# A change to a kernel

A Trainium2 kernel in Tile for eight cores. Each change is traced through the code before it is run; then its result is given, and at the end why.

## The inputs

From the reference program:

~~~python
D_MODEL = 2048
BATCH = 1
SEQ = 256
DEPTH = 1
CTX_LEN = 256
GRID_W = 64
D_CONV = D_MODEL // 2
CONV_WIDTH = 31
CONV_PAD = (CONV_WIDTH - 1) // 2
D_HGRN = D_MODEL // 2
HGRN_HEAD_DIM = 128
HGRN_HEADS = D_HGRN // HGRN_HEAD_DIM
HGRN_CHUNK = 64
D_FF = 4 * D_MODEL
N_MOD = 6
EPS = 1e-6
D_IN = 5 * D_HGRN + 2 * D_CONV + 2 * D_MODEL
kernel_name = 'hybrid_conformer_hgrn2_diffusion_block'
_drawn_inputs = setup_float32
def setup_float32(seed: int = 0) -> dict:
    key = jax.random.key(0)
    ks = jax.random.split(key, 24)
    f32 = jnp.float32
    def nrm(k, shape, scale):
        return jax.random.normal(k, shape, f32) * scale
    def gain(k, shape):
        return 1.0 + 0.05 * jax.random.normal(k, shape, f32)
    return {
        'x': nrm(ks[0], (BATCH, SEQ, D_MODEL), 1.0),
        'c': nrm(ks[1], (BATCH, D_MODEL), 1.0),
        'ctx': nrm(ks[2], (BATCH, CTX_LEN, D_MODEL), 1.0),
        'c_ctx': nrm(ks[3], (D_MODEL,), 1.0),
        'w_mod': nrm(ks[4], (DEPTH, D_MODEL, N_MOD * D_MODEL), 0.5 * D_MODEL ** -0.5),
        'b_mod': nrm(ks[5], (DEPTH, N_MOD * D_MODEL), 0.02),
        'norm_pre_mix': gain(ks[6], (DEPTH, D_MODEL)),
        'norm_post_mix': gain(ks[7], (DEPTH, D_MODEL)),
        'norm_pre_mlp': gain(ks[8], (DEPTH, D_MODEL)),
        'norm_post_mlp': gain(ks[9], (DEPTH, D_MODEL)),
        'w_in': nrm(ks[10], (DEPTH, D_MODEL, D_IN), D_MODEL ** -0.5),
        'conv_dw_w': nrm(ks[11], (DEPTH, CONV_WIDTH, D_CONV), CONV_WIDTH ** -0.5),
        'conv_dw_b': nrm(ks[12], (DEPTH, D_CONV), 0.02),
        'conv_ln_g': gain(ks[13], (DEPTH, D_CONV)),
        'conv_ln_b': nrm(ks[14], (DEPTH, D_CONV), 0.02),
        'conv_pw_w': nrm(ks[15], (DEPTH, D_CONV, D_MODEL), D_CONV ** -0.5),
        'hgrn_lb_logits': nrm(ks[16], (2, DEPTH + 1, D_HGRN), 0.5),
        'hgrn_norm_g': gain(ks[17], (DEPTH, D_HGRN)),
        'hgrn_out_w': nrm(ks[18], (DEPTH, D_HGRN, D_MODEL), D_HGRN ** -0.5),
        'w_out': nrm(ks[19], (DEPTH, D_MODEL, D_MODEL), D_MODEL ** -0.5),
        'mlp_w1': nrm(ks[20], (DEPTH, D_MODEL, D_FF), D_MODEL ** -0.5),
        'mlp_w2': nrm(ks[21], (DEPTH, D_FF, D_MODEL), D_FF ** -0.5),
    }
def setup_float32(seed=0):
    import zlib
    import numpy as np
    out = dict(_drawn_inputs(seed))
    spreads = {}
    factors = {'ctx': 5.557,
     'c_ctx': 6.981,
     'norm_pre_mix': 3.022,
     'norm_post_mix': 3.584,
     'norm_pre_mlp': 3.554,
     'norm_post_mlp': 3.82,
     'conv_dw_b': 20.792,
     'conv_ln_g': 23.655,
     'conv_ln_b': 61.48,
     'hgrn_lb_logits': 6.371,
     'hgrn_norm_g': 5.442}
    for name, (base, spread) in spreads.items():
        noise = np.random.default_rng([zlib.crc32(name.encode()), seed]).standard_normal(out[name].shape)
        drawn = base * np.exp(spread * noise) if base else spread * noise
        out[name] = __import__('jax').numpy.asarray(drawn.astype(out[name].dtype))
    for name, factor in factors.items():
        out[name] = (out[name] * factor).astype(out[name].dtype)
    return out
def setup_inputs():
    return {k: jnp.asarray(v).astype(jnp.bfloat16) for k, v in setup_float32(0).items()}
~~~

## The kernel

This version passes the check below. Parts that the changes do not touch are left out, as marked.

~~~python
import ml_dtypes
import numpy as np
from concourse import bass, mybir
BF = mybir.dt.bfloat16
F32 = mybir.dt.float32
U16 = mybir.dt.uint16
ALU = mybir.AluOpType
AF = mybir.ActivationFunctionType
ET = mybir.EngineType
GROUPS = [list(range(8))]
EPS = 1e-6
LEVELS = (1, 2, 4, 8, 16, 32, 64)
def input_shard_spec():
    return {}
def _identity():
    return np.eye(128).astype(ml_dtypes.bfloat16)
def kernel(tc, ins, outs):
    nc = tc.nc
    with tc.manual_schedule(engines={ET.PE, ET.Activation, ET.DVE, ET.SP}):
        _body(tc, nc, ins, outs[0])
def _body(tc, nc, ins, out):
    v, s, g, pe, sp = nc.vector, nc.scalar, nc.gpsimd, nc.tensor, nc.sync
# ... lines 23 to 29 left out
    ):
        def ps(name, shape=(128, 512), dt=F32, tag="p"):
            return pp.tile(list(shape), dt, name=name, tag=tag, **({} if tag == "p" else {"bufs": 1}))
        KB = 1024
        place = {}
        def region(start, *names):
            at = start
            for nm, size in names:
                place[nm] = at
                at += size
# ... lines 40 to 53 left out
        def sb(name, shape, dt=F32, **kw):
            if name in place:
                return wp.tile(list(shape), dt, name=name, offset=place[name])
            return ap.tile(list(shape), dt, name=name, **kw)
        def gather(dst, src, stream, sems=1):
            with tc.collective(replica_groups=GROUPS, shared_outs=[dst[:]], sems=sems, stream=stream) as cc:
                inc = cc.remote_dma_broadcast_einops(dst[:], src, remote_sem=cc.sems[0], repeat="R p f -> S p R f")
                cc.wait_inc(cc.sems[0], inc, acquire=[dst[:]])
        ra = sb("ra", [32, 128], BF)
        s.dma_start(out=ra[0:16, :], in_=ins["c"][0, :].rearrange("(a b) -> a b", b=128))
        s.dma_start(out=ra[16:32, :], in_=ins["c_ctx"][:].rearrange("(a b) -> a b", b=128))
        ident = sb("ident", [128, 128], BF)
        s.dma_start(out=ident[:], in_=eye[:, :])
        stacked = sb("stacked", [128, 64], BF)
        mk = sb("mk", [128, 8, 128], BF)
        sel = sb("sel", [128, 2, 32], BF)
        samef = sb("samef", [128, 128])
        xr = wp.tile([128, 4, 2048], BF, name="xr", offset=0)
        wm1 = wp.tile([128, 16, 512], BF, name="wm1", offset=16 * KB)
        wi = {}
        off = 32 * KB
        for nm, wdt in (("ff", 128), ("fb", 128), ("q", 128), ("i", 128), ("cg", 128), ("cv", 128), ("g", 128),
                        ("gc", 256), ("gh", 256)):
            wi[nm] = wp.tile([128, 16, wdt], BF, name="wi_" + nm, offset=off)
            off += 16 * wdt * 2
        wm2 = wp.tile([128, 16, 768], BF, name="wm2", offset=76 * KB)
        wm3 = wp.tile([128, 16, 256], BF, name="wm3", offset=100 * KB)
        wpw = wp.tile([128, 8, 256], BF, name="wpw", offset=108 * KB)
        wo = wp.tile([128, 8, 256], BF, name="wo", offset=112 * KB)
        wout = wp.tile([128, 2, 2048], BF, name="wout", offset=116 * KB)
        sync = mybir.DependencyInfo(mybir.DependencyClass.Sync, mybir.DependencyReason.DATA)
        chain = []
        def load(out_, in_, after=None, lag=None):
            d = sp.dma_start(out=out_, in_=in_).ins
            if after is not None:
                tc.add_manual_dep(d, after.name, sync)
            if lag is not None:
                tc.add_manual_dep(d, chain[-lag].name, sync)
            chain.append(d)
        def load_k(out_, in_, parts, between=0, after=None, **kw):
            step = out_.shape[1] // parts
            for n in range(parts):
                load(out_[:, n * step:(n + 1) * step, :], in_[:, n * step:(n + 1) * step, :],
                     after=after if n == 0 else None, **kw)
                if between:
                    fill(between)
        for t in range(2):
            load(xr[:, t, :], x[0, t * 128:t * 128 + 128, :])
        pid = sp.partition_id()
        def wmod_cols(chunk):
            return w_mod[0, :, bass.ds(pid * 256 + chunk * 2048, 256)].rearrange("(k p) n -> p k n", p=128)
        offs = {"i": 0, "ff": 1024, "fb": 2048, "q": 3072, "g": 4096}
        def load_wi(nm, parts=2, **kw):
            t = wi[nm]
            if nm in offs:
                load_k(t, w_in[0, :, bass.ds(pid * 128 + offs[nm], 128)].rearrange("(k p) n -> p k n", p=128), parts, **kw)
            elif nm in ("cv", "cg"):
                base = 5120 if nm == "cv" else 6144
                for h in range(2):
                    load(t[:, :, h * 64:(h + 1) * 64],
                         w_in[0, :, bass.ds(pid * 64 + base + h * 512, 64)].rearrange("(k p) n -> p k n", p=128),
                         lag=kw["lag"])
            else:
                base = 7168 if nm == "gc" else 9216
                load_k(t, w_in[0, :, bass.ds(pid * 256 + base, 256)].rearrange("(k p) n -> p k n", p=128), parts, **kw)
        rbm = sb("rbm", [4, 128], BF)
        rbn = sb("rbn", [16, 128], BF)
        rowed = lambda ap_: ap_.rearrange("(a b) -> a b", b=128)
        def load_mod_rows(dst, h):
            sp.dma_start(out=dst, in_=rowed(ins["b_mod"][0, bass.ds(pid * 256 + h * 2048, 256)]))
        def load_gain_rows(dst, nm):
            sp.dma_start(out=dst, in_=rowed(ins[nm][0, bass.ds(pid * 256, 256)]))
        load_mod_rows(rbm[0:2, :], 0)
        load_mod_rows(rbm[2:4, :], 1)
        load_gain_rows(rbn[0:2, :], "norm_pre_mix")
        for h in range(2):
            for kh in range(2):
                load(wm1[:, kh * 8:kh * 8 + 8, h * 256:(h + 1) * 256], wmod_cols(h)[:, kh * 8:kh * 8 + 8, :])
        rb = sb("rb", [28, 128], BF)
        v.memset(rb[:], 0.0)
        cw = ins["conv_dw_w"]
        hh, hv = bass.ds(pid * 64, 64), bass.ds(pid * 64 + 512, 64)
        small = [lambda: sp.dma_start(out=rb[23:27, :],
                                      in_=ins["hgrn_lb_logits"][:, :, bass.ds(pid * 128, 128)].rearrange("a b n -> (a b) n")),
                 lambda: sp.dma_start(out=rb[0:16, 0:64], in_=cw[0, 0:31:2, hh]),
                 lambda: sp.dma_start(out=rb[0:15, 64:128], in_=cw[0, 1:31:2, hh]),
                 lambda: sp.dma_start(out=rb[16:20, 64:128], in_=cw[0, 12:19:2, hv]),
                 lambda: sp.dma_start(out=rb[16:19, 0:64], in_=cw[0, 13:18:2, hv])]
        for n, nm in enumerate(("conv_dw_b", "conv_ln_g", "conv_ln_b")):
            small.append(lambda n=n, nm=nm: sp.dma_start(out=rb[20 + n:21 + n, 0:64], in_=ins[nm][0:1, hh]))
            small.append(lambda n=n, nm=nm: sp.dma_start(out=rb[20 + n:21 + n, 64:128], in_=ins[nm][0:1, hv]))
        small.append(lambda: sp.dma_start(out=rb[27:28, :], in_=ins["hgrn_norm_g"][0:1, bass.ds(pid * 128, 128)]))
        for h in range(4):
            small.append(lambda h=h: load_mod_rows(rbn[2 + 2 * h:4 + 2 * h, :], 2 + h))
        for n, nm in enumerate(("norm_post_mix", "norm_pre_mlp", "norm_post_mlp")):
            small.append(lambda n=n, nm=nm: load_gain_rows(rbn[10 + 2 * n:12 + 2 * n, :], nm))
        xo = sb("xo", [128, 2, 256], BF)
        for ch in range(8):
            small.append(lambda ch=ch: sp.dma_start(
                out=xo[ch * 16:(ch + 1) * 16, :, :],
                in_=x[0].rearrange("(j t) f -> t j f", j=2)[bass.ds(pid * 16, 16), :, ch * 256:(ch + 1) * 256]))
        def fill(n):
            for _ in range(min(n, len(small))):
                small.pop(0)()
        gcw = w_in[0, :, bass.ds(pid * 256 + 7168, 256)].rearrange("(k p) n -> p k n", p=128)
        load(wi["gc"][:, 0:8, :], gcw[:, 0:8, :])
        load(wi["gc"][:, 8:12, :], gcw[:, 8:12, :])
        mhalf = sb("mhalf", [128, 2])
        v.memset(mhalf[:], -0.5)
        epst = sb("epst", [128, 1])
        v.memset(epst[:], EPS)
        g8 = sb("g8", [128, 4, 2])
        v.memset(g8[:], 1.0)
        warm = sb("warm", [128, 1])
        s.activation(warm[:], epst[:], AF.Sigmoid)
        rst = sb("rst", [128, 4])
        ssq = sb("ssq", [128, 2, 4])
        dg = sb("dg", [128, 4, 128], BF)
        junk = sb("junk", [128, 256], BF)
        sqj = sb("sqj", [128, 1024], BF)
        sqd = sb("sqd", [128, 1024], BF)
        def square_sum(t):
            v.scalar_tensor_tensor(sqd[:], xr[:, t, 0:1024], 1.0, xr[:, t, 0:1024], ALU.mult, ALU.mult,
                                   accum_out=ssq[:, 0, t:t + 1])
            s.activation(sqj[:], xr[:, t, 1024:2048], AF.Square, accum_out=ssq[:, 1, t:t + 1])
        def token_scale(w):
            sl = slice(2 * w, 2 * w + 2)
            v.tensor_tensor(rst[:, sl], ssq[:, 0, sl], ssq[:, 1, sl], ALU.add)
            v.tensor_scalar(rst[:, sl], rst[:, sl], 1.0 / 2048, EPS, ALU.mult, ALU.add)
            last = g.tensor_tensor(rst[:, sl], rst[:, sl], mhalf[:, 0:2], ALU.pow)
            for t in (2 * w, 2 * w + 1):
                v.tensor_scalar(dg[:, t, :], ident[:], rst[:, t:t + 1], None, ALU.mult)
            return last.ins
        square_sum(0)
        pc = ps("pc", (128, 32), BF)
        pe.transpose(pc[:], ra[:], ident[0:32, 0:32])
        sgc_ = sb("sgc_", [128, 32])
        s.activation(sgc_[:], pc[:], AF.Sigmoid)
        identf = sb("identf", [128, 128])
        v.tensor_copy(identf[:], ident[:])
        sct = sb("sct", [128, 16, 2], BF)
        v.tensor_tensor(sct[:].rearrange("p k w -> p w k"), pc[:].rearrange("p (w k) -> p w k", w=2),
                        sgc_[:].rearrange("p (w k) -> p w k", w=2), ALU.mult)
        prm = ps("prm", (128, 6), BF)
        pe.transpose(prm[:, 0:4], rbm[:], ident[0:4, 0:4])
        pe.transpose(prm[:, 4:6], rbn[0:2, :], ident[0:2, 0:2])
        cm1 = sb("cm1", [128, 6])
        v.tensor_copy(cm1[:], prm[:])
        pm = ps("pm", (128, 2, 2, 2))
        def mod1(h):
            for b in range(2):
                for k in range(16):
                    pe.matmul(pm[:, h, b, :], lhsT=wm1[:, k, h * 256 + b * 128:h * 256 + b * 128 + 128], rhs=sct[:, k, :],
                              start=k == 0, stop=k == 15)
        square_sum(1)
        mod1(0)
        x_scaled = token_scale(0)
        def transpose_pair(w, kp, tag="p"):
            px = ps("px", tag=tag)
            for kk in range(2):
                k = kp * 2 + kk
                for t in range(2):
                    pe.matmul(px[:, kk * 256 + t * 128:kk * 256 + (t + 1) * 128],
                              lhsT=xr[:, w * 2 + t, k * 128:(k + 1) * 128], rhs=dg[:, w * 2 + t, :], start=True, stop=True)
            return px
        v.tensor_tensor(stacked[:], ident[:, 0:64], ident[:, 64:128], ALU.add)
        v.tensor_copy(mk[:, 0, :], ident[:])
        blk = [sb(f"blk{n}", [128, 128], BF) for n in range(2)]
        same_block = ident
        for n, b in enumerate(LEVELS):
            halves = same_block[:].rearrange("p (n h b) -> p n h b", h=2, b=b)
            wider = blk[n % 2]
            shape = [128, 64 // b, 2, b]
            v.tensor_tensor(wider[:].rearrange("p (n h b) -> p n h b", h=2, b=b), halves[:, :, 0:1, :].to_broadcast(shape),
                            halves[:, :, 1:2, :].to_broadcast(shape), ALU.add)
            v.tensor_tensor(mk[:, 1 + n, :], wider[:], same_block[:], ALU.subtract)
            same_block = wider
        xp = [transpose_pair(0, kp, "p" if kp < 5 else ("Zf", "Zr")[kp - 5]) for kp in range(4)]
        mod1(1)
        m1s = sb("m1s", [128, 2, 2, 2])
        v.tensor_tensor(m1s[:].rearrange("p h b w -> p (h b) w"), pm[:].rearrange("p h b w -> p (h b) w"),
                        cm1[:, 0:4].unsqueeze(2).to_broadcast([128, 4, 2]), ALU.add)
        m1_ready = v.scalar_tensor_tensor(m1s[:, 1], m1s[:, 1], 1.0, cm1[:, 4:6].unsqueeze(2).to_broadcast([128, 2, 2]),
                                          ALU.add, ALU.mult).ins
        mcol = sb("mcol", [128, 8, 8])
        xp += [transpose_pair(0, kp, "p" if kp < 5 else ("Zf", "Zr")[kp - 5]) for kp in range(4, 7)]
        gather(mcol, m1s[:].rearrange("p h b w -> p (h b w)"), "m1", sems=16)
        mc = mcol[:].rearrange("p r (h b w) -> p r h b w", h=2, b=2)
        load(wi["gc"][:, 12:16, :], gcw[:, 12:16, :], after=m1_ready)
        for t in (2, 3):
            load(xr[:, t, :], ctx[0, t % 2 * 128:t % 2 * 128 + 128, :])
            fill(3)
        load_wi("q", lag=4, between=3)
        load_wi("ff", lag=3, between=2)
        load_wi("fb", lag=3, between=2)
        for nm in ("cg", "cv", "i", "g", "gh"):
            load_wi(nm, lag=3, between=2)
        for h in range(2):
            load(wpw[h * 64:(h + 1) * 64],
                 ins["conv_pw_w"][0, h * 512:(h + 1) * 512, bass.ds(pid * 256, 256)].rearrange("(k p) n -> p k n", p=64), lag=3)
        load(wo[:], ins["hgrn_out_w"][0, :, bass.ds(pid * 256, 256)].rearrange("(k p) n -> p k n", p=128), lag=3)
        ht = sb("ht", [128, 16, 512], BF)
        def modulate_pair(px, w, kp):
            for kk in range(2):
                k = kp * 2 + kk
                sl = ht[:, k, w * 256:(w + 1) * 256]
                src_, sc_, sh_ = px[:, kk * 256:(kk + 1) * 256], mc[:, kp, 1, kk, w:w + 1], mc[:, kp, 0, kk, w:w + 1]
                if k % 2:
                    s.activation(sl, src_, AF.Identity, scale=sc_, bias=sh_)
                else:
                    v.tensor_scalar(sl, src_, sc_, sh_, ALU.mult, ALU.add)
        xp.append(transpose_pair(0, 7))
        for kp in range(8):
            modulate_pair(xp[kp], 0, kp)
        dgc = sb("dgc", [128, 20, 64], BF)
        tok = sb("tok", [128, 16])
        uh = sb("uh", [128, 4, 94], BF)
        uv = sb("uv", [128, 11, 64], BF)
        zer = sb("zer", [128, 256])
        std = sb("std", [128, 2, 128], BF)
        with tc.issue_after(x_scaled):
            g.memset(zer[:], 0.0)
            g.memset(sel[:], 0.0)
            g.memset(std[:], 0.0)
            g.memset(uh[:], 0.0)
            g.memset(uv[:], 0.0)
        class Proj:
            def __init__(self, nm, w=0, blk=0):
                self.t, self.k, self.nm, self.w, self.blk = ps("p_" + nm), 0, nm, w, blk
            def go(self, n=16):
                for k in range(self.k, self.k + n):
                    rhs = ht[:, k, self.w * 256:(self.w + 1) * 256]
                    pe.matmul(self.t[:, 0:256], lhsT=wi[self.nm][:, k, self.blk * 128:(self.blk + 1) * 128], rhs=rhs,
                              start=k == 0, stop=k == 15)
                self.k += n
                return self.t[:, 0:256]
        gate = {nm: sb("gate_" + nm, [128, 2, 256], BF) for nm in ("gc", "gh")}
        def gates(nm, pieces):
            both = [Proj(nm, blk=b) for b in range(2)]
            for _ in range(pieces):
                for b in range(2):
                    both[b].go(16 // pieces)
            for b in range(2):
                s.activation(gate[nm][:, b, :], both[b].t[:, 0:256], AF.Sigmoid)
        square_sum(2)
        square_sum(3)
        token_scale(1)
        v.tensor_reduce(tok[:], ident[:].rearrange("p (c t) -> p t c", t=16), mybir.AxisListType.X, ALU.add)
        for h in range(2):
            v.tensor_copy(sel[:, h, h * 16:h * 16 + 16], tok[:])
# ... lines 304 to 310 left out
        pr = ps("pr", (128, 28), BF)
        pe.transpose(pr[:], rb[:], ident[0:28, 0:28])
        cols = sb("cols", [128, 28])
        v.tensor_copy(cols[:], pr[:])
# ... lines 315 to 319 left out
        s.activation(lb[:], lbd[:], AF.Sigmoid)
        v.tensor_scalar(olb[:], lb[:], -1.0, 1.0, ALU.mult, ALU.add)
        g.tensor_tensor(dgc[:], stacked[:].unsqueeze(1).to_broadcast([128, 20, 64]),
                        cols[:, 0:20].unsqueeze(2).to_broadcast([128, 20, 64]), ALU.mult)
# ... lines 324 to 329 left out
        def context_keys(d, pf):
            nm = ("ff", "fb")[d]
            sg = sb(f"sg_{nm}1", [128, 256])
            s.activation(sg[:], pf, AF.Sigmoid)
            fc = sb(f"fc{d}", [128, 256])
            ec = sb(f"ec{d}", [128, 256])
            kc = sb(f"kc{d}", [128, 256])
            src = sg[:][:, rev] if d == 0 else sg[:]
            g.tensor_scalar(fc[:], src, olb[:, d:d + 1], lb[:, d:d + 1], ALU.mult, ALU.add)
            g.tensor_scalar(kc[:], fc[:], -1.0, 1.0, ALU.mult, ALU.add)
            def finish():
                v.memset(ec[:, 0:1], 1.0)
                v.tensor_tensor_scan(ec[:, 1:256], fc[:, 0:255], zer[:, 0:255], 1.0, ALU.mult, ALU.add)
                o_ = kst[:, d, :][:, rev] if d == 0 else kst[:, d, :]
                v.scalar_tensor_tensor(o_, kc[:], 1.0, ec[:], ALU.mult, ALU.mult)
            return finish
        rev = slice(None, None, -1)
        Tf = sb("Tf", [128, 2, 256])
        Tr = sb("Tr", [128, 2, 256])
        Zf = ps("Zf", (128, 2, 256), tag="Zf")
        Zr = ps("Zr", (128, 2, 256), tag="Zr")
        for d, nm in enumerate(("ff", "fb")):
            sg = sb(f"sg_{nm}0", [128, 256])
            s.activation(sg[:], Proj(nm).go(), AF.Sigmoid)
            v.tensor_scalar(Tf[:, d, :], sg[:], olb[:, d:d + 1], lb[:, d:d + 1], ALU.mult, ALU.add)
            v.tensor_scalar(Tr[:, 1 - d, :], sg[:][:, rev], olb[:, d:d + 1], lb[:, d:d + 1], ALU.mult, ALU.add)
            zq, tq = (Zf, Tf) if d == 0 else (Zr, Tr)
            zk, tk = (Zr, Tr) if d == 0 else (Zf, Tf)
            v.scalar_tensor_tensor(zq[:, 0, :], q[:] if d == 0 else q[:][:, rev], 1.0, tq[:, 0, :], ALU.mult, ALU.mult)
            v.tensor_scalar(zk[:, 1, :], tk[:, 1, :], -1.0, 1.0, ALU.mult, ALU.add)
            if d == 0:
                context_keys(0, Proj("ff", w=1).go())()
        Ts = [(Tf, Tr)]
        for li in range(7):
            pair = []
            for z, prev in zip("fr", Ts[-1]):
                tn = sb(f"T{z}{2 << li}", [128, 2, 128 >> li])
                tv = prev[:].rearrange("p c (n h) -> p c n h", h=2)
                (g if li else v).tensor_tensor(tn[:], tv[:, :, :, 0], tv[:, :, :, 1], ALU.mult)
                pair.append(tn)
            Ts.append(tuple(pair))
        XY = [sb(f"XY{n}", [128, 2, 256], BF) for n in range(10)]
        sto = sb("sto", [128, 2, 128], BF)
        def level(li):
            B = (LEVELS + (128,))[li]
# ... lines 375 to 386 left out
        def scores(n):
            t = ps("sc", (128, 2, 128))
            for sj in range(2):
                tj = 1 - sj if n == 8 else sj
                pe.matmul(t[:, sj, :], lhsT=XY[n][:, 1, sj * 128:(sj + 1) * 128], rhs=XY[n][:, 0, tj * 128:(tj + 1) * 128],
                          start=True, stop=True)
            if n == 8:
                v.tensor_copy(sto[:], t[:])
            else:
                m = mk[:, n, :].bitcast(U16).unsqueeze(1).to_broadcast([128, 2, 128])
                v.copy_predicated(std[:], m, t[:])
        kk_ = sb("kk_", [128, 256])
        def diagonal():
            g.tensor_tensor(kk_[:], Tf[:, 0, :], Tf[:, 1, :], ALU.add)
            g.tensor_scalar(XY[0][:, 1, :], kk_[:], -1.0, 2.0, ALU.mult, ALU.add)
            g.tensor_copy(XY[0][:, 0, :], q[:])
        def conv_inputs(cvs, scg):
            g.tensor_tensor(uh[0:64, :, 15:79], cvs[0:64].rearrange("p (r c) -> p r c", c=64),
                            scg[0:64, :].rearrange("p (r c) -> p r c", c=64), ALU.mult)
            g.tensor_copy(uh[64:128, :, 14:78], uh[0:64, :, 15:79])
            g.tensor_tensor(uv[64:128, 3:7, :], cvs[64:128].rearrange("p (r c) -> p r c", c=64),
                            scg[64:128, :].rearrange("p (r c) -> p r c", c=64), ALU.mult)
            last = g.tensor_copy(uv[0:64, 2:6, :], uv[64:128, 3:7, :])
            with tc.issue_after(last.ins):
                diagonal()
        vt = sb("vt", [128, 4, 128], BF)
        class Values:
            def __init__(self, h):
                self.h, self.t = h, ps("pv", (128, 2, 128))
            def go(self, t):
                for k in range(16):
                    pe.matmul(self.t[:, t, :], lhsT=ht[:, k, (self.h * 2 + t) * 128:(self.h * 2 + t + 1) * 128],
                              rhs=wi["i"][:, k, :], start=k == 0, stop=k == 15)
            def out(self):
                s.copy(vt[:, self.h * 2:self.h * 2 + 2, :], self.t[:])
# ... lines 422 to 434 left out
        conv_inputs(cvs, scg)
        pfbc_ = Proj("fb", w=1)
        pfbc_.go(8)
        scores(3)
# ... lines 439 to 450 left out
        level(6)
        finish_b = context_keys(1, pfbc)
        scores(7)
        for k in range(8, 16):
            pe.matmul(pch[0:64, 0:256], lhsT=dgc[:, k, :], rhs=uh[:, :, 2 * k:2 * k + 64], start=False, stop=k == 15)
        for k in range(4):
            pe.matmul(pcw[64:128, 0:256], lhsT=dgc[:, 16 + k, :], rhs=uv[:, 2 * k:2 * k + 4, :], start=k == 0, stop=k == 3)
        us = sb("us", [128, 256], BF)
        level(7)
        s.activation(us[64:128], pcw[64:128, 0:256], AF.Identity, bias=cols[64:128, 20:21])
        v.tensor_scalar(us[0:64], pch[0:64, 0:256], cols[0:64, 20:21], None, ALU.add)
        s.copy(XY[9][:, 0, :], Zf[:, 0, :])
        s.copy(XY[9][:, 1, :], Zr[:, 0, :][:, rev])
        scores(8)
        va.go(1)
        put = ps("put", (128, 2, 128), BF, tag="Zf")
        bst = sb("bst", [128, 2, 6])
        for tj in range(2):
            pe.transpose(put[:, tj, :], us[:, tj * 128:(tj + 1) * 128], ident[:])
        for tj in range(2):
            b_sent = v.bn_stats(bst[:, tj, :], put[:, tj, :]).ins
        bsa = sb("bsa", [128, 8, 12])
        gather(bsa, bst[:].rearrange("p a b -> p (a b)"), "u")
        load(wm2[:, 0:4, 0:256], wmod_cols(2)[:, 0:4, :], lag=4)
        load_k(wm2[:, 4:16, 0:256], wmod_cols(2)[:, 4:16, :], 3, after=b_sent, lag=4)
        def load_wout(n, after=None):
            load(wout[:, :, n * 512:(n + 1) * 512],
                 ins["w_out"][0, bass.ds(pid * 256, 256), n * 512:(n + 1) * 512].rearrange("(k p) n -> p k n", p=128),
                 lag=4, after=after)
        for n in range(3):
            load_wout(n)
        finish_b()
        va.out()
        mv = sb("mv", [128, 2, 2])
        lrs = sb("lrs", [128, 2])
        un = sb("un", [128, 2, 128], BF)
        bsc = sb("bsc", [128, 2, 8, 6])
        v.tensor_copy(bsc[:].rearrange("p t r f -> p r t f"), bsa[:].rearrange("p r (t f) -> p r t f", t=2))
        for tj in range(2):
            v.bn_aggr(mv[:, tj, :], bsc[:, tj].rearrange("p r f -> p (r f)"))
        v.tensor_scalar(lrs[:], mv[:, :, 1], EPS, None, ALU.add)
        g.tensor_tensor(lrs[:], lrs[:], mhalf[:, 0:2], ALU.pow)
        vb = Values(1)
        vb.go(0)
        vb.go(1)
        vb.out()
        scores(0)
        pk = ps("pk", (128, 2, 2, 128), BF)
        for d in range(2):
            for t in range(2):
                pe.transpose(pk[:, d, t, :], kst[:, d, t * 128:(t + 1) * 128], ident[:])
        kt_ = sb("kt_", [128, 2, 2, 128], BF)
        s.copy(kt_[:], pk[:])
        pg_ = Proj("g")
        pg_.go(4)
        pst = ps("pst", (128, 2, 128))
        for d in range(2):
            for t in range(2):
                pe.matmul(pst[:, d, :], lhsT=kt_[:, d, t, :], rhs=vt[:, 2 + t, :], start=t == 0, stop=t == 1)
        st0 = sb("st0", [128, 2, 128], BF)
        s.copy(st0[:], pst[:])
        pg_.go(4)
        for tj in range(2):
            v.tensor_scalar(un[:, tj, :], put[:, tj, :], mv[:, tj, 0:1], lrs[:, tj:tj + 1], ALU.subtract, ALU.mult)
        pun = ps("pun", (128, 256), BF)
        for tj in range(2):
            pe.transpose(pun[:, tj * 128:(tj + 1) * 128], un[:, tj, :], ident[:])
        po = ps("po", (128, 2, 128), tag="Zr")
        for tj in range(2):
# ... lines 520 to 527 left out
        s.activation(zsg[:], pun[:], AF.Sigmoid, scale=cols[:, 21:22], bias=cols[:, 22:23])
        v.tensor_scalar(zl[:], pun[:], cols[:, 21:22], cols[:, 22:23], ALU.mult, ALU.add)
        oss = sb("oss", [128, 2])
        ors = sb("ors", [128, 2])
        on = sb("on", [128, 2, 128], BF)
        for tj in range(2):
            s.activation(junk[:, 0:128], po[:, tj, :], AF.Square, accum_out=oss[:, tj:tj + 1])
        v.tensor_scalar(ors[:], oss[:], 1.0 / 128, EPS, ALU.mult, ALU.add)
        v.scalar_tensor_tensor(zs[:], zl[:], 1.0, zsg[:], ALU.mult, ALU.mult)
        za = sb("za", [128, 8, 256], BF)
# ... lines 538 to 542 left out
        v.tensor_tensor(on[:], po[:], ors[:].unsqueeze(2).to_broadcast([128, 2, 128]), ALU.mult)
        gg = sb("gg", [128, 256])
        v.scalar_tensor_tensor(gg[:], pg, cols[:, 27:28], sgg[:], ALU.mult, ALU.mult)
        def gh_block(t, j, b, ks=range(16)):
            for k in ks:
                pe.matmul(t[:, b, :], lhsT=wi["gh"][:, k, b * 128:(b + 1) * 128], rhs=ht[:, k, j * 128:(j + 1) * 128],
                          start=k == 0, stop=k == 15)
        def gh_out(t, j):
            s.activation(gate["gh"][:, :, j * 128:(j + 1) * 128], t[:], AF.Sigmoid)
        pgh = ps("pgh", (128, 2, 128))
        gh_block(pgh, 0, 0)
        pot = ps("pot", (128, 256), BF)
        for tj in range(2):
            pe.transpose(pot[:, tj * 128:(tj + 1) * 128], on[:, tj, :], ident[:])
        os_ = sb("os_", [128, 256], BF)
        o_sent = v.tensor_tensor(os_[:], pot[:], gg[:], ALU.mult).ins
        oa = sb("oa", [128, 8, 256], BF)
        gather(oa, os_[:], "o")
        load_wout(3, after=o_sent)
        load_k(wm2[:, :, 256:512], wmod_cols(3), 4, lag=4)
        load_k(wm2[:, :, 512:768], wmod_cols(4), 4, lag=4)
        gh_block(pgh, 0, 1)
        gh_out(pgh, 0)
        w1 = wp.tile([128, 16, 1024], BF, name="w1", offset=0)
        w1_parts = [(f, k) for f in range(4) for k in range(0, 16, 4)]
        def load_w1(lo, hi, after=None):
            for f, k in w1_parts[lo:hi]:
                load(w1[:, k:k + 4, f * 256:(f + 1) * 256],
                     ins["mlp_w1"][0, k * 128:(k + 4) * 128, bass.ds(pid * 1024 + f * 256, 256)].rearrange(
                         "(k p) n -> p k n", p=128), lag=4, after=after)
                after = None
        prn = ps("prn", (128, 16), BF)
        pe.transpose(prn[:], rbn[:], ident[0:16, 0:16])
        cm = sb("cm", [128, 16])
        v.tensor_copy(cm[:], prn[:])
        v.tensor_scalar(cm[:, 6:8], prn[:, 6:8], 1.0, None, ALU.add)
        v.tensor_copy(g8[:, 0, :], cm[:, 10:12])
        v.tensor_copy(g8[:, 2:4, :], cm[:, 12:16].rearrange("p (a b) -> p a b", b=2))
        m2c = sb("m2c", [128, 4, 2])
        vec = {}
        m2_sent = []
        def mod2_columns(w, c0, n, steps={}):
            t = ps("pm2", (128, 2 * n))
            for f in range(2 * n):
                for k in range(16):
                    pe.matmul(t[:, f:f + 1], lhsT=w[:, k, f * 128:(f + 1) * 128], rhs=sct[:, k, 0:1], start=k == 0, stop=k == 15)
                if f in steps:
                    steps[f]()
            mine = m2c[:, c0:c0 + n, :]
            v.tensor_tensor(mine.rearrange("p a b -> p (a b)"), t[:], cm[:, 2 + 2 * c0:2 + 2 * (c0 + n)], ALU.add)
            m2_sent.append(v.tensor_tensor(mine, mine, g8[:, c0:c0 + n, :], ALU.mult).ins)
            every = sb(f"m2a{c0}", [128, 8, 2 * n])
            gather(every, mine.rearrange("p a b -> p (a b)"), f"m2{c0}")
            return every
        def mod2_wide(every, c0, n):
            wide = sb(f"wide{c0}", [128, 2 * n, 8, 16])
            g.tensor_copy(wide[:], every[:].rearrange("p r a -> p a r").unsqueeze(3).to_broadcast([128, 2 * n, 8, 16]))
            return wide
        def mod2_rows(wide, c0, n):
            for a in range(n):
                t = ps("pvec", (128, 256))
                for b in range(2):
                    pe.matmul(t[:, b * 128:(b + 1) * 128], lhsT=wide[:, 2 * a + b].rearrange("p r q -> p (r q)"), rhs=identf[:],
                              start=True, stop=True)
                vec[c0 + a] = sb(f"vec{c0 + a}", [128, 256])
                v.tensor_copy(vec[c0 + a][:], t[:])
        m2a = mod2_columns(wm2[:, :, 0:256], 0, 1)
        t1 = sb("t1", [128, 2, 2, 128])
        t2 = sb("t2", [128, 2, 2, 128])
        mt = sb("mt", [128, 2, 256], BF)
        def outproj(w, src, nm, j, b, dst):
            js = slice(j * 128, j * 128 + 128)
            t = ps("yo", (128, 128))
            for r in range(8):
                pe.matmul(t[:], lhsT=w[:, r, b * 128:(b + 1) * 128], rhs=src[:, r, js], start=r == 0, stop=r == 7)
            v.tensor_tensor(dst[:, j, b], t[:], gate[nm][:, b, js], ALU.mult)
        def merged(j, b):
            outproj(wo, oa, "gh", j, b, t2)
            v.tensor_tensor(mt[:, b, j * 128:j * 128 + 128], t2[:, j, b], t1[:, j, b], ALU.add)
        class Block:
            def __init__(self, lhs, w, kn, n, ys, step=None):
                self.ys, self.n = ys, n
                self.parts = 2 if n == 3 or kn == 2 or step is not None else 1
                wdt = 512 // self.parts
                self.t = []
                for h in range(self.parts):
                    if h and step is not None:
                        step()
                    t = ps("py", (128, wdt))
                    for k in range(kn):
                        pe.matmul(t[:], lhsT=lhs(k), rhs=w[:, k, n * 512 + h * wdt:n * 512 + (h + 1) * wdt],
                                  start=k == 0, stop=k == kn - 1)
                    self.t.append(t)
            def out(self, act, both=False):
                c = self.n * 512
                if both:
                    return [s.copy(self.ys[:, c + h * 256:c + h * 256 + 256], self.t[h][:]) for h in range(2)][1].ins
                if self.parts == 2:
                    s.copy(self.ys[:, c:c + 256], self.t[0][:])
                    return v.tensor_copy(self.ys[:, c + 256:c + 512], self.t[1][:]).ins
                return (s.copy if act else v.tensor_copy)(self.ys[:, c:c + 512], self.t[0][:]).ins
        def scatter(j, ys, name):
            yr = sb(f"yr{j}", [128, 2048], BF)
            with tc.collective(replica_groups=GROUPS, shared_outs=[yr[:]], sems=1, stream=f"{name}{j}") as cc:
                inc = cc.remote_dma_broadcast_einops(yr[:], ys[:], remote_sem=cc.sems[0],
                                                     rearrange="R (S q) f -> S (R q) f", sizes=dict(S=8, R=8))
                cc.wait_inc(cc.sems[0], inc, acquire=[yr[:]])
            return yr
        halves = {}
        def scatter_part(j, ys, lo, hi):
            if lo == 0:
                halves[j] = sb(f"yz{j}", [128, 2048], BF)
            yr = halves[j][:, lo:hi]
            with tc.collective(replica_groups=GROUPS, shared_outs=[yr], sems=1, stream=f"zh{j}{lo}") as cc:
                inc = cc.remote_dma_broadcast_einops(yr, ys[:, lo:hi], remote_sem=cc.sems[0],
                                                     rearrange="R (S q) f -> S (R q) f", sizes=dict(S=8, R=8))
                cc.wait_inc(cc.sems[0], inc, acquire=[yr])
            return halves[j]
        def reduce(yr):
            t = ps("pred", (128, 256))
            for c in range(4):
                for h in range(2):
                    at_ = 2 * c + h
                    pe.matmul(t[c * 32:(c + 1) * 32, :], lhsT=sel[:, h, :], rhs=yr[:, at_ * 256:(at_ + 1) * 256],
                              start=h == 0, stop=h == 1, tile_position=(0, c * 32))
            return t
        def row_std(ss, name):
            t = ps("pss", (128, 1))
            pe.matmul(t[:], lhsT=samef[:], rhs=ss[:], start=True, stop=True)
            r = sb("r" + name, [128, 1])
            s.activation(r[:], t[:], AF.Sqrt, scale=1.0 / 2048, bias=epst[:])
            return r
        def row_rstd(ss, name):
            r = row_std(ss, name)
            v.reciprocal(r[:], r[:])
            return r
        marker = sb("marker", [1, 1], BF)
        def heat(n):
            t = ps("heat", tag="Zf")
            for _ in range(n):
                pe.matmul(t[:], lhsT=ident[:], rhs=wout[:, 0, 0:512], start=True, stop=True)
        class Mid:
            def __init__(self, j, yr):
                self.j, self.yr = j, yr
            def a(self):
                j = self.j
                t = reduce(self.yr)
                self.ss = sb(f"ssa{j}", [128, 1])
                s.activation(junk[:], t[:], AF.Square, accum_out=self.ss[:])
                self.yg = sb(f"yg{j}", [128, 256])
                v.tensor_tensor(self.yg[:], t[:], vec[0][:], ALU.mult)
            def b(self):
                j = self.j
                r = row_rstd(self.ss, f"a{j}")
                self.x1 = sb(f"x1{j}", [128, 256])
                v.scalar_tensor_tensor(self.x1[:], self.yg[:], r[:], xo[:, j, :], ALU.mult, ALU.add)
                self.ss = sb(f"ssb{j}", [128, 1])
                s.activation(junk[:], self.x1[:], AF.Square, accum_out=self.ss[:])
            def c(self):
                self.c1()
                self.c2()
            def c1(self):
                self.r2 = row_std(self.ss, f"b{self.j}")
            def c2(self):
                j, r = self.j, self.r2
                v.reciprocal(r[:], r[:])
                self.h2b = sb(f"h2b{j}", [128, 256], BF)
                v.tensor_scalar(self.h2b[:], self.x1[:], r[:], None, ALU.mult)
            def d(self):
                j = self.j
                ph = ps("ph", (128, 2, 128), BF)
                for b in range(2):
                    pe.transpose(ph[:, b, :], self.h2b[:, b * 128:(b + 1) * 128], ident[:])
                scaled = sb(f"h2{j}", [128, 2, 8, 16])
                hs_ = sb(f"hs{j}", [128, 256], BF)
                col = lambda a: m2b[:, :, 2 * a:2 * a + 2].rearrange("p r b -> p b r").unsqueeze(3).to_broadcast([128, 2, 8, 16])
                v.tensor_tensor(scaled[:], ph[:].rearrange("p b (r q) -> p b r q", q=16), col(1), ALU.mult)
                sent = v.tensor_tensor(hs_[:].rearrange("p (b r q) -> p b r q", b=2, q=16), scaled[:], col(0), ALU.add)
                self.ha = sb(f"ha{j}", [128, 8, 256], BF)
                gather(self.ha, hs_[:], f"h{j}")
                if j == 0:
                    return g.tensor_copy(marker[:], hs_[0:1, 0:1]).ins
                return sent.ins
        ysend = [sb(f"ym{j}", [128, 2048], BF) for j in range(2)]
        wout_block = lambda j, n: Block(lambda k: mt[:, k, j * 128:(j + 1) * 128], wout, 2, n, ysend[j])
        conv_block = lambda j, b: outproj(wpw, za, "gc", j, b, t1)
        for b in range(2):
            conv_block(0, b)
# ... lines 731 to 736 left out
        load_w1(0, 5, after=y_sent)
# ... lines 738 to 745 left out
        def merge_rest():
            for b in range(2):
                merged(1, b)
# ... lines 749 to 751 left out
        load_w1(5, 7, after=m2_sent[-1])
# ... lines 753 to 760 left out
        load_w1(7, 15, after=y_sent)
        w2 = wp.tile([128, 8, 2048], BF, name="w2", offset=32 * KB)
        def load_w2(n, after=None):
            for k in range(0, 8, 2):
                load(w2[:, k:k + 2, n * 512:(n + 1) * 512],
                     ins["mlp_w2"][0, bass.ds(pid * 1024 + k * 128, 256), n * 512:(n + 1) * 512].rearrange(
                         "(k p) n -> p k n", p=128), lag=4, after=after)
                after = None
        at = [sb(f"at{j}", [128, 8, 128], BF) for j in range(2)]
        class Up:
            def __init__(self, m, fp, cut=()):
                self.m, self.fp = m, fp
                edges = [0, *cut, 16]
                one = None if cut else ps("pa", (128, 2, 128))
                self.ts = [one] if one is not None else [ps("pa", (128, 1, 128)) for _ in range(2)]
                self.todo = [[(f, k) for f in range(2) for k in range(lo, hi)] for lo, hi in zip(edges, edges[1:])]
            def go(self, passes=None, steps={}):
                m, fp = self.m, self.fp
                hv_ = m.ha[:].rearrange("p s (b ch q) -> p b ch s q", b=2, ch=8)
                passes = len(self.todo) if passes is None else passes
                order, self.todo = sum(self.todo[:passes], []), self.todo[passes:]
                for n, (f, k) in enumerate(order):
                    t = self.ts[0][:, f, :] if len(self.ts) == 1 else self.ts[f][:, 0, :]
                    pe.matmul(t, lhsT=w1[:, k, (fp * 2 + f) * 128:(fp * 2 + f + 1) * 128], rhs=hv_[:, k % 2, k // 2],
                              start=k == 0, stop=k == 15)
                    if n % 4 == 3 and n // 4 in steps:
                        steps[n // 4]()
                if self.todo:
                    return self
                at_ = fp * 2
                for t in self.ts:
                    w = 2 // len(self.ts)
                    rl = sb("rl", [128, w, 128])
                    s.activation(rl[:], t[:], AF.Relu)
                    v.scalar_tensor_tensor(at[m.j][:, at_:at_ + w, :], t[:], 0.0, rl[:], ALU.max, ALU.mult)
                    at_ += w
        sent = []
        Up(m0, 0).go(steps={5: m1.a, 7: m1.b})
        Up(m0, 1, (8, 12)).go(steps={4: m1.c, 6: lambda: sent.append(m1.d())})
        load_w1(15, 16, after=sent[0])
        for n in range(3):
            load_w2(n)
        load_k(wm3, wmod_cols(5), 4, lag=4)
        load_w2(3)
        Up(m0, 2).go()
        last = Up(m0, 3, (8, 12)).go(2)
        Up(m1, 0).go()
        last.go()
        for n in range(1, 4):
            Up(m1, n).go()
        class Tail:
            def __init__(self, m, yr):
                self.m, self.yr = m, yr
            def a(self):
                j = self.m.j
                t = reduce(self.yr)
                self.ss = sb(f"ssc{j}", [128, 1])
                s.activation(junk[:], t[:], AF.Square, accum_out=self.ss[:])
                self.yg = sb(f"y2g{j}", [128, 256])
                v.tensor_tensor(self.yg[:], t[:], vec[3][:], ALU.mult)
            def b(self, parts):
                j = self.m.j
                r = row_rstd(self.ss, f"c{j}")
                x2 = sb(f"x2{j}", [128, 256], BF)
                v.scalar_tensor_tensor(x2[:], self.yg[:], r[:], self.m.x1[:], ALU.mult, ALU.add)
                self.fa = []
                n = 128 // parts
                for p in range(parts):
                    fa = wp.tile([128, 8 // parts, 256], BF, name=f"fa{j}{p}", offset=place[f"fa{j}"] + p * 4 * KB // parts)
                    with tc.collective(replica_groups=GROUPS, shared_outs=[fa[:]], sems=1, stream=f"f{j}{p}") as cc:
                        inc = cc.remote_dma_broadcast_einops(fa[:], x2[p * n:(p + 1) * n, :], remote_sem=cc.sems[0],
                                                             repeat="R (c q) f -> S (R q) c f", sizes=dict(c=8 // parts))
                        cc.wait_inc(cc.sems[0], inc, acquire=[fa[:]])
                    self.fa.append(fa)
            def c(self, after=None):
                j = self.m.j
                n = 2048 // len(self.fa)
                for p, fa in enumerate(self.fa):
                    d = sp.dma_start(out=out[0, j * 128:(j + 1) * 128, p * n:(p + 1) * n], in_=fa[:].rearrange("p c f -> p (c f)")).ins
                    if after is not None:
                        tc.add_manual_dep(d, after.name, sync)
        y2 = [sb(f"ys{j}", [128, 2048], BF) for j in range(2)]
        w2_block = lambda j, n, step=None: Block(lambda k: at[j][:, k, :], w2, 8, n, y2[j], step).out(n % 2)
        w2_block(0, 0)
        w2_block(0, 1)
# ... lines 846 to 852 left out
        t0.a()
        w2_block(1, 1, lambda: t0.b(1))
        t1_ = Tail(m1, None)
        scatter_part(1, y2[1], 0, 1024)
        w2_block(1, 2)
# ... lines 858 to 865 left out
~~~

## The check

Each version is built for the chip and then run in the instruction-level simulator with its race detector on. The run must end, and the outputs must be finite and agree with the reference within bounds. A version can fail by a data race, a semaphore race, a deadlock, NaN or inf, wrong values, a read of memory that it has not written, or a refusal by the build. The simulator fills memory that was never written with NaN and refuses most reads of bytes that still belong to an earlier tile. Tile gives a tile its slot at its first write; tiles of one tag take their slots in the order in which the code first writes them, while other ready work may be reordered; a deadlock over slots is found when the kernel is built. The race detector takes semaphore waits and drains, with what follows from them, as order. Queue order serves between TensorE's matmuls and transposes, except in the row-tile case below; on another engine it does not order a compute instruction's write after an earlier compute instruction's read, whatever the distance. It also counts as data races, when nothing orders them, two engines on one PSUM bank and 32-partition quadrant, reads included; two matmuls from different row tiles of one tiling mode into one bank and quadrant; and two Pool instructions in which different Q7 cores both read or both write the same 16 partitions, the cores being counted from each operand's start partition. A wait on an engine's compute instruction covers its earlier compute instructions. Most reads of SBUF or PSUM bytes last written under another tensor's name are refused, padding included.

## Change 1, to the kernel above

~~~diff
--- before.py
+++ after.py
@@ -116,16 +116,14 @@
             else:
                 base = 7168 if nm == "gc" else 9216
                 load_k(t, w_in[0, :, bass.ds(pid * 256 + base, 256)].rearrange("(k p) n -> p k n", p=128), parts, **kw)
-        rbm = sb("rbm", [4, 128], BF)
-        rbn = sb("rbn", [16, 128], BF)
-        rowed = lambda ap_: ap_.rearrange("(a b) -> a b", b=128)
-        def load_mod_rows(dst, h):
-            sp.dma_start(out=dst, in_=rowed(ins["b_mod"][0, bass.ds(pid * 256 + h * 2048, 256)]))
-        def load_gain_rows(dst, nm):
-            sp.dma_start(out=dst, in_=rowed(ins[nm][0, bass.ds(pid * 256, 256)]))
-        load_mod_rows(rbm[0:2, :], 0)
-        load_mod_rows(rbm[2:4, :], 1)
-        load_gain_rows(rbn[0:2, :], "norm_pre_mix")
+        rbm = sb("rbm", [3, 256], BF)
+        rbn = sb("rbn", [7, 256], BF)
+        def load_mod_rows(dst, lo, hi):
+            sp.dma_start(out=dst, in_=ins["b_mod"][0, :].rearrange("(h n) -> h n", n=2048)[lo:hi, bass.ds(pid * 256, 256)])
+        def load_gain_row(dst, nm):
+            sp.dma_start(out=dst, in_=ins[nm][0:1, bass.ds(pid * 256, 256)])
+        load_mod_rows(rbm[0:2, :], 0, 2)
+        load_gain_row(rbm[2:3, :], "norm_pre_mix")
         for h in range(2):
             for kh in range(2):
                 load(wm1[:, kh * 8:kh * 8 + 8, h * 256:(h + 1) * 256], wmod_cols(h)[:, kh * 8:kh * 8 + 8, :])
@@ -140,13 +138,13 @@
                  lambda: sp.dma_start(out=rb[16:20, 64:128], in_=cw[0, 12:19:2, hv]),
                  lambda: sp.dma_start(out=rb[16:19, 0:64], in_=cw[0, 13:18:2, hv])]
         for n, nm in enumerate(("conv_dw_b", "conv_ln_g", "conv_ln_b")):
-            small.append(lambda n=n, nm=nm: sp.dma_start(out=rb[20 + n:21 + n, 0:64], in_=ins[nm][0:1, hh]))
-            small.append(lambda n=n, nm=nm: sp.dma_start(out=rb[20 + n:21 + n, 64:128], in_=ins[nm][0:1, hv]))
+            small.append(lambda n=n, nm=nm: sp.dma_start(
+                out=rb[20 + n:21 + n, :].rearrange("o (h c) -> o h c", h=2),
+                in_=ins[nm][0:1, :].rearrange("o (h c) -> o h c", h=2)[:, :, bass.ds(pid * 64, 64)]))
         small.append(lambda: sp.dma_start(out=rb[27:28, :], in_=ins["hgrn_norm_g"][0:1, bass.ds(pid * 128, 128)]))
-        for h in range(4):
-            small.append(lambda h=h: load_mod_rows(rbn[2 + 2 * h:4 + 2 * h, :], 2 + h))
+        small.append(lambda: load_mod_rows(rbn[0:4, :], 2, 6))
         for n, nm in enumerate(("norm_post_mix", "norm_pre_mlp", "norm_post_mlp")):
-            small.append(lambda n=n, nm=nm: load_gain_rows(rbn[10 + 2 * n:12 + 2 * n, :], nm))
+            small.append(lambda n=n, nm=nm: load_gain_row(rbn[4 + n:5 + n, :], nm))
         xo = sb("xo", [128, 2, 256], BF)
         for ch in range(8):
             small.append(lambda ch=ch: sp.dma_start(
@@ -194,11 +192,11 @@
         sct = sb("sct", [128, 16, 2], BF)
         v.tensor_tensor(sct[:].rearrange("p k w -> p w k"), pc[:].rearrange("p (w k) -> p w k", w=2),
                         sgc_[:].rearrange("p (w k) -> p w k", w=2), ALU.mult)
-        prm = ps("prm", (128, 6), BF)
-        pe.transpose(prm[:, 0:4], rbm[:], ident[0:4, 0:4])
-        pe.transpose(prm[:, 4:6], rbn[0:2, :], ident[0:2, 0:2])
+        prm = ps("prm", (128, 2, 4), BF)
+        for a in range(2):
+            pe.transpose(prm[:, a, 0:3], rbm[:, a * 128:(a + 1) * 128], ident[0:3, 0:3])
         cm1 = sb("cm1", [128, 6])
-        v.tensor_copy(cm1[:], prm[:])
+        v.tensor_copy(cm1[:].rearrange("p (h a) -> p a h", a=2), prm[:, :, 0:3])
         pm = ps("pm", (128, 2, 2, 2))
         def mod1(h):
             for b in range(2):
@@ -242,15 +240,16 @@
         load(wi["gc"][:, 12:16, :], gcw[:, 12:16, :], after=m1_ready)
         for t in (2, 3):
             load(xr[:, t, :], ctx[0, t % 2 * 128:t % 2 * 128 + 128, :])
-            fill(3)
-        load_wi("q", lag=4, between=3)
-        load_wi("ff", lag=3, between=2)
-        load_wi("fb", lag=3, between=2)
+            fill(2)
+        load_wi("q", lag=4, between=1)
+        load_wi("ff", lag=3, between=1)
+        load_wi("fb", lag=3, between=1)
         for nm in ("cg", "cv", "i", "g", "gh"):
-            load_wi(nm, lag=3, between=2)
+            load_wi(nm, lag=3, between=1)
         for h in range(2):
             load(wpw[h * 64:(h + 1) * 64],
                  ins["conv_pw_w"][0, h * 512:(h + 1) * 512, bass.ds(pid * 256, 256)].rearrange("(k p) n -> p k n", p=64), lag=3)
+        fill(2)
         load(wo[:], ins["hgrn_out_w"][0, :, bass.ds(pid * 256, 256)].rearrange("(k p) n -> p k n", p=128), lag=3)
         ht = sb("ht", [128, 16, 512], BF)
         def modulate_pair(px, w, kp):
@@ -479,6 +478,7 @@
                  lag=4, after=after)
         for n in range(3):
             load_wout(n)
+            fill(3)
         finish_b()
         va.out()
         mv = sb("mv", [128, 2, 2])
@@ -571,11 +571,12 @@
                      ins["mlp_w1"][0, k * 128:(k + 4) * 128, bass.ds(pid * 1024 + f * 256, 256)].rearrange(
                          "(k p) n -> p k n", p=128), lag=4, after=after)
                 after = None
-        prn = ps("prn", (128, 16), BF)
-        pe.transpose(prn[:], rbn[:], ident[0:16, 0:16])
+        prn = ps("prn", (128, 2, 8), BF)
+        for a in range(2):
+            pe.transpose(prn[:, a, 0:7], rbn[:, a * 128:(a + 1) * 128], ident[0:7, 0:7])
         cm = sb("cm", [128, 16])
-        v.tensor_copy(cm[:], prn[:])
-        v.tensor_scalar(cm[:, 6:8], prn[:, 6:8], 1.0, None, ALU.add)
+        v.tensor_copy(cm[:, 2:16].rearrange("p (h a) -> p a h", a=2), prn[:, :, 0:7])
+        v.tensor_scalar(cm[:, 6:8], cm[:, 6:8], 1.0, None, ALU.add)
         v.tensor_copy(g8[:, 0, :], cm[:, 10:12])
         v.tensor_copy(g8[:, 2:4, :], cm[:, 12:16].rearrange("p (a b) -> p a b", b=2))
         m2c = sb("m2c", [128, 4, 2])
@@ -798,10 +799,9 @@
         Up(m0, 0).go(steps={5: m1.a, 7: m1.b})
         Up(m0, 1, (8, 12)).go(steps={4: m1.c, 6: lambda: sent.append(m1.d())})
         load_w1(15, 16, after=sent[0])
-        for n in range(3):
+        for n in range(4):
             load_w2(n)
         load_k(wm3, wmod_cols(5), 4, lag=4)
-        load_w2(3)
         Up(m0, 2).go()
         last = Up(m0, 3, (8, 12)).go(2)
         Up(m1, 0).go()
~~~

### Trace

1. Hunks in order.
 - a: `rbm` becomes [3, 256] and `rbn` [7, 256]; the row loaders are rewritten, and the `norm_pre_mix` gain moves from `rbn` to `rbm` row 2.
 - b: the conv bias and gain rows of `rb` become one DMA each; `rbn` gets one four-row load and three one-row loads.
 - c: `prm` becomes (128, 2, 4), filled by two 3-column transposes; `cm1` is filled through a permuted view.
 - d: smaller `fill` arguments per load, plus `fill(2)` before `wo`.
 - e: `fill(3)` inside the `load_wout` loop.
 - f: `prn` becomes (128, 2, 8), filled by two 7-column transposes; `cm` is filled from column 2, and the +1 is done in place.
 - g: `load_w2(3)` moves ahead of the `wm3` loads.

2. Hunk a, DRAM side. `b_mod` row 0 has 6·2048 = 12288 elements; `rearrange("(h n) -> h n", n=2048)` gives [6, 2048]. `[0:2, bass.ds(pid * 256, 256)]` is [2, 256], row h starting at h·2048 + pid·256, the former address. For pid 7 the slice ends at 2048, so it stays inside. The destination `rbm[0:2, :]` is [2, 256], and `load_gain_row(rbm[2:3, :], ...)` moves [1, 256] to [1, 256]. Partitions step by dim 0 alone. Rows 0, 1 and 2 are all written before the transposes read them.

3. Hunk b, conv rows. The destination `rb[20 + n:21 + n, :]` viewed as `o h c` is [1, 2, 64]; the source is [1, 2, 512] sliced to [1, 2, 64] at pid·64. Half 0 starts at pid·64 and half 1 at 512 + pid·64, which are `hh` and `hv`, landing in columns 0:64 and 64:128 as before. Does a later dim of the SBUF side step partitions? Its step is 64 elements within a 128-element row, so the dim-0 rule in the Trainium skill's DMA page is met. Rows 20 to 22 were set by `v.memset(rb[:], 0.0)`, and Tile orders each DMA after that write.

4. `rbn`: `load_mod_rows(rbn[0:4, :], 2, 6)` moves [4, 256]; the gains go to rows 4, 5 and 6. All seven rows are filled, with both 128-column halves.

5. Does every entry of `small` still get issued before its reader? Entries: 1 for `hgrn_lb_logits`, 4 for the taps, 3 conv, 1 `hgrn_norm_g`, 1 mod, 3 gains, 8 `xo`, making 21. Pops: the two context loads take 2 each, making 4; `q` has two parts of one, making 6; `ff` 8; `fb` 10. `cg` and `cv` take the branch without `fill`. `i` 12, `g` 14, `gh` 16, `fill(2)` 18. The first `load_wout` trip pops 3 more, making 21; the second and third trips find the list empty, and `min(n, len(small))` handles that.

6. Readers against that order. Entries 1 to 9 write `rb`; the ninth is popped during `fb`, before the code of `pe.transpose(pr[:], rb[:], ...)`. Entries 10 to 13 write `rbn`, the last in `g`; its reader `prn` comes much later. Entries 14 to 21 are `xo` chunks 0 to 7; chunks 5, 6 and 7 go in the `load_wout` loop. The printed reader is `xo[:, j, :]` in `Mid.b`, defined and used later, so program order still places write before read and Tile gives the waits. No index is lost: 128 partitions are covered in eight groups of 16.

7. Can a delayed `xo` load collide with another tenant of its bytes? Placement lines 40 to 53 are left out. `xo` was already live from its earlier loads to `Mid.b`; the delay moves only within that life.

8. Hunk c, transposes. For a = 0 the input is `rbm[:, 0:128]`, [3, 128], identity [3, 3], output [128, 3] at `prm[:, 0, 0:3]`, bytes 0 to 5. For a = 1 the output starts at byte 8. Is an odd count dangerous? The Trainium skill's PSUM page says 2-byte transposes write pairs as 4-byte words and a last slot without partner is paired with zero. So a = 0 writes slots 0,1 and then 2 with slot 3 zeroed; slot 3 is the pad. a = 1 writes slots 4 to 7. The next block is untouched because its stride is 4, and both starts are 4-byte aligned. The second transpose may clear `has_written` bits, but not data, and nothing accumulates there.

9. The copy reads `prm[:, :, 0:3]`, all written; the pad is never read. The output `cm1[:].rearrange("p (h a) -> p a h", a=2)` is [128, 2, 3], with element (a, h) at column 2h + a. Columns: h = 0 in 0,1; h = 1 in 2,3; the gain in 4,5. Readers use `cm1[:, 0:4]` as (h b) and `cm1[:, 4:6]` as the gain, so the values agree. The output is fp32 in SBUF with a strided view, and the single PSUM input is bf16 at 2-byte alignment, legal for VectorE.

10. Hunk f. `prn[:, a, 0:7]` starts at bytes 0 and 16; the seventh slot pairs with pad slot 7, zeroed inside the same block. The copy goes to `cm[:, 2:16]`, 14 columns = 7 · 2, at column 2 + 2h + a. Mod rows 0 to 3 occupy 2 to 9 and gains 10 to 15. Formerly chunk 2 + h sat in rows 2 + 2h and gains in 10 + 2n: identical.

11. Is `cm[:, 0:2]`, now unwritten, read? `mod2_columns` reads from `2 + 2 * c0`, at least 2; `g8` takes 10:12 and 12:16; the +1 takes 6:8. Columns 0 and 1 have no printed reader. Their gain was already used through `cm1`.

12. `v.tensor_scalar(cm[:, 6:8], cm[:, 6:8], 1.0, None, ALU.add)` reads what the copy just wrote on the same engine. The Trainium skill's VectorE page warns that this needs a semaphore; Tile tracks the read-after-write on `cm` and supplies it. Input and output coincide exactly, two columns, so no partial overlap arises. The value is bf16 widened to fp32 plus 1, as before.

13. Hunk g. `w2` spans 32 to 64 KiB and `wm3` 100 to 108 KiB, so neither load touches the other's bytes. `w2` is first written by `load_w2(0)` either way. The new order puts four `load_w2(3)` DMAs before four `wm3` ones; `lag=4` makes each depend on an earlier chain member, so no cycle forms. Neither block waits on `after` here. Consumers `w2_block` come later in the code; the `wm3` consumer is not printed, but it must follow the loads, whose place against compute is unchanged.

14. SP blocking in hunk e: the added `xo` DMAs follow `load_wout(0)` and wait for nothing computed later, so no wait is closed into a loop. Space: `rbm` and `rbn` each grow by 256 bytes per partition; that is small, and the total cannot be formed.

15. Weighing. No fault was found. The riskiest new access is the odd-width transpose into `prm` and `prn`; the shapes `(128, 2, 4)` and `(128, 2, 8)` hold the spilled zero in an unread pad. The residual doubt is the unseen placement lines. The forecast is that the version passes.

Verdict before the run: it passes the check (chance of passing: 88 in 100).

### Result

The version passed the check.

## Why change 1 passed

A near version read memory that it had not written, or went out of bounds:

~~~text
concourse.bass_interp.WorkerFailure: Worker process crashed during simulation: 1 (exit code 1), 2 (exit code 1), 3 (exit code 1), 4 (exit code 1), 6 (exit code 1), 7 (exit code 1), 8 (exit code 1)
Worker 1 raised ValueError: rbm_134: access pattern [[256, 2], [1, 256]] at element offset 0, with 2-byte elements, spans bytes [0, 512) of each partition, counted from the tensor's first byte there, but the tensor's bytes there are [0, 256). On trn2 a run past the end does not wrap into the next partition: it lands on whatever is allocated after the tensor in the same one. Keep the access inside the tensor, or allocate one tensor that covers the whole range
[cut]
~~~

From that version to this one (the hunks that bear on the fault; 2 others are left out):

~~~diff
--- before.py
+++ after.py
@@ -117,14 +117,12 @@
                 base = 7168 if nm == "gc" else 9216
                 load_k(t, w_in[0, :, bass.ds(pid * 256 + base, 256)].rearrange("(k p) n -> p k n", p=128), parts, **kw)
-        rbm = sb("rbm", [4, 128], BF)
-        rbn = sb("rbn", [16, 128], BF)
-        rowed = lambda ap_: ap_.rearrange("(a b) -> a b", b=128)
+        rbm = sb("rbm", [3, 256], BF)
+        rbn = sb("rbn", [7, 256], BF)
         def load_mod_rows(dst, lo, hi):
-            src = ins["b_mod"][0, :].rearrange("(h n) -> h n", n=2048)[lo:hi, bass.ds(pid * 256, 256)]
-            sp.dma_start(out=dst.rearrange("(h a) b -> h a b", a=2), in_=src.rearrange("h (a b) -> h a b", b=128))
-        def load_gain_rows(dst, nm):
-            sp.dma_start(out=dst, in_=rowed(ins[nm][0, bass.ds(pid * 256, 256)]))
-        load_mod_rows(rbm[:, :], 0, 2)
-        load_gain_rows(rbn[0:2, :], "norm_pre_mix")
+            sp.dma_start(out=dst, in_=ins["b_mod"][0, :].rearrange("(h n) -> h n", n=2048)[lo:hi, bass.ds(pid * 256, 256)])
+        def load_gain_row(dst, nm):
+            sp.dma_start(out=dst, in_=ins[nm][0:1, bass.ds(pid * 256, 256)])
+        load_mod_rows(rbm[0:2, :], 0, 2)
+        load_gain_row(rbm[2:3, :], "norm_pre_mix")
         for h in range(2):
             for kh in range(2):
@@ -145,7 +143,7 @@
                 in_=ins[nm][0:1, :].rearrange("o (h c) -> o h c", h=2)[:, :, bass.ds(pid * 64, 64)]))
         small.append(lambda: sp.dma_start(out=rb[27:28, :], in_=ins["hgrn_norm_g"][0:1, bass.ds(pid * 128, 128)]))
-        small.append(lambda: load_mod_rows(rbn[2:10, :], 2, 6))
+        small.append(lambda: load_mod_rows(rbn[0:4, :], 2, 6))
         for n, nm in enumerate(("norm_post_mix", "norm_pre_mlp", "norm_post_mlp")):
-            small.append(lambda n=n, nm=nm: load_gain_rows(rbn[10 + 2 * n:12 + 2 * n, :], nm))
+            small.append(lambda n=n, nm=nm: load_gain_row(rbn[4 + n:5 + n, :], nm))
         xo = sb("xo", [128, 2, 256], BF)
         for ch in range(8):
~~~

The place most likely to break was the merged row load, one DMA for several modulation chunks. Its destination is now `rbm[0:2, :]` of a `[3, 256]` tile: dim 0 steps one row per chunk and the 256-element run is exactly the row, 512 bytes. `rbn[0:4, :]` of `[7, 256]` has the same form, and the source, `[lo:hi, bass.ds(pid * 256, 256)]`, matches row for row.

The near version kept `rbm` at `[4, 128]` and wrote through `dst.rearrange("(h a) b -> h a b", a=2)`. Its `a` walks partitions as a later dim. The message shows the result, `[[256, 2], [1, 256]]`: dim 0 steps two rows of 128 and the inner run is 256 elements, 512 bytes against a row of 256. It names `rbm_134`; `rbn[2:10, :]` went through the same helper, and its refusal is not run. The rule is in the message and in the DMA page: a later dim stays in its partition.

The changed layout needs transposes of 3 and 7 columns. The blocks of 4 and 8 leave an unread pad slot for the zero that completes the last pair, and the permuted copies restore columns 2h + a.

On a chip. No chip run of this version is shown, and a pass in the simulator leaves that open.

The trace in hindsight. The forecast was right. Step 2 decided it: destinations of `[2, 256]` and `[1, 256]`, with "Partitions step by dim 0 alone". Step 4 gives the same for `rbn`, and step 3 makes the partition test on `rb`. Step 15 ranks the odd-width transposes as riskiest; the near run places the nearer danger in the row load, which steps 2 and 4 had closed. Recounted: 21 entries, 18 issued before `load_wout`, three after the first trip; columns 2h + a, from 2 for `cm`. Step 7 rested on left-out placement lines and step 13 on an unprinted `wm3` consumer; the pass settles both for the simulator.

To carry over. When several row loads are merged into one DMA, check that the SBUF side steps partitions in dim 0 only and that each inner run fits one row of the tile. If the tile is reshaped for this, recheck the column order that its transposes and copies deliver.
